# A change to a kernel

A Trainium2 kernel in raw Bass. Each change is traced through the code before it is run; then its result is given, and at the end why.

## The inputs

From the reference program:

~~~python
D_MODEL = 1024
BATCH = 1
SEQ = 1024
DEPTH = 2
CHUNK = 64
Q_BLOCK = 128
RMS_EPS = 1e-6
N_BUCKETS = 32
MAX_DISTANCE = 128
A_HEADS = 4
A_HEAD_DIM = 64
A_V_DIM = 2 * A_HEAD_DIM
A_WIDTH = A_HEADS * A_V_DIM
B_HEADS = 8
B_HEAD_DIM = 64
B_WIDTH = B_HEADS * B_HEAD_DIM
IDX_HEADS = 8
IDX_DIM = 64
TOPK_MAX = 256
BIAS_HEADS = A_HEADS + B_HEADS
L0_WIDTH = A_WIDTH + B_WIDTH
L0_SIZES = (A_HEADS * 2 * A_HEAD_DIM, A_HEADS * 2 * A_HEAD_DIM, A_WIDTH,
            B_WIDTH, B_HEAD_DIM, B_HEAD_DIM,
            IDX_HEADS * IDX_DIM, IDX_DIM, IDX_HEADS,
            L0_WIDTH)
L0_COLS = sum(L0_SIZES)
C_HEADS = 16
C_NOPE = 64
C_ROPE = 32
C_V = 64
Q_LORA = 384
KV_LORA = 256
C_WIDTH = C_HEADS * C_V
ROPE_THETA = 10000.0
L1_SIZES = (Q_LORA, KV_LORA, C_ROPE, C_WIDTH)
L1_COLS = sum(L1_SIZES)
N_EVEN = (DEPTH + 1) // 2
N_ODD = DEPTH // 2
DEPTH_2 = 1
HEAD_DIM = 64
MIX_WIDTH = D_MODEL
ATTN_WIDTH = MIX_WIDTH // 2
FOURIER_WIDTH = MIX_WIDTH - ATTN_WIDTH
Q_PER_KV = 4
def setup_inputs(seed=0):
    out = dict(first_inputs(seed))
    for name, value in second_inputs(seed + 1).items():
        if name != "x":
            out[name + "_2"] = value
    return out
def setup_inputs(seed=0):
    import zlib
    import numpy as np
    out = dict(_drawn_inputs(seed))
    spreads = {}
    factors = {'e_norm': 3.543,
     'e_lam_k1': 5.14,
     'e_lam_q2': 5.408,
     'e_subln': 7.591,
     'o_norm': 8.0,
     'o_q_norm': 8.0,
     'o_kv_norm': 8.0,
     'final_norm': 2.769,
     'rel_bias_2': 4.604,
     'b_ada_2': 3.554,
     'norm_mix_g_2': 8.0,
     'norm_ffn_g_2': 8.0,
     'b_fourier_2': 8.0,
     'q_norm_g_2': 8.0,
     'k_norm_g_2': 8.0,
     'sink_2': 8.0}
    for name, (base, spread) in spreads.items():
        noise = np.random.default_rng([zlib.crc32(name.encode()), seed]).standard_normal(out[name].shape)
        drawn = base * np.exp(spread * noise) if base else spread * noise
        out[name] = __import__('jax').numpy.asarray(drawn.astype(out[name].dtype))
    for name, factor in factors.items():
        out[name] = (out[name] * factor).astype(out[name].dtype)
    return out
~~~

## The kernel

This version passes the check below. Parts that the changes do not touch are left out, as marked.

~~~python
import math
from contextlib import ExitStack
import numpy as np
import concourse.bass as bass
from concourse import mybir
F32 = mybir.dt.float32
F32R = mybir.dt.float32r
I32 = mybir.dt.int32
U32 = mybir.dt.uint32
BF16 = mybir.dt.bfloat16
ALU = mybir.AluOpType
ACT = mybir.ActivationFunctionType
# ... lines 13 to 15 left out
D = 1024
NB = SEQ // P
# ... lines 18 to 32 left out
class Core:
    def __init__(self, nc, ctx):
        self.nc, self.ctx = nc, ctx
        self.scope = ctx
        self.taken = []
    def sb(self, name, shape, dtype=F32):
        return self.scope.enter_context(self.nc.sbuf_tensor(name, shape, dtype))
    def sem(self, name):
        self.taken.append(self.nc.alloc_semaphore(name=name))
        return self.taken[-1]
# ... lines 43 to 52 left out
class Chain:
    def __init__(self, core, name):
        self.sem, self.n, self.eng = core.sem(name), 0, None
# ... lines 56 to 65 left out
class Tables:
    def __init__(self, k, a, t, onehot, band, lamv, lamp):
        self.nc, self.a, self.t, self.onehot, self.band, self.lamv, self.lamp = k.nc, a, t, onehot, band, lamv, lamp
        self.tab1 = k.sb("tab1", [32, 12])
        self.tab2 = k.sb("tab2", [32, 8])
        self.far = k.sb("tab_far", [12, 1])
        self.lamd = k.sb("lamd", [P, 4])
        self.ident_in = k.sem("tb_ident_in")
        self.in_, self.lam_in, self.pe_ = k.sem("tb_in"), k.sem("tb_lam_in"), k.sem("tb_pe")
        self.dot, self.ex, self.ready = k.sem("tb_dot"), k.sem("tb_exp"), k.sem("tb_rows")
        self.link = Chain(k, "tb_chain")
# ... lines 77 to 83 left out
    def load_lambda(self, e):
        for i, n in enumerate(("e_lam_q1", "e_lam_k1", "e_lam_q2", "e_lam_k2")):
# ... lines 86 to 92 left out
        nc, link, ps, rows_ = self.nc, self.link, self.t.ps, self.t.bias_rows
        link.eng = e
# ... lines 95 to 99 left out
        nc, link = self.nc, self.link
# ... lines 101 to 110 left out
        nc, link, neg = self.nc, self.link, self.t.neglam
# ... lines 112 to 114 left out
class Norm:
    BUFS = 3
    def __init__(self, k, tag, t, src, gain, hT, ndim=D, keep=None, banks=range(4), xbuf=None, junk=None):
# ... lines 118 to 126 left out
        self.junk = k.sb(f"{tag}_junk", [P, ndim])[:] if junk is None else junk
# ... lines 128 to 134 left out
        self.scaled = k.sem(f"{tag}_scaled")
        self.turned, self.moved = k.sem(f"{tag}_turned"), k.sem(f"{tag}_moved")
        self.link = Chain(k, f"{tag}_chain")
# ... lines 138 to 146 left out
    def act(self, e, b):
# ... lines 148 to 155 left out
        self.nc.scalar.activation(self.junk, self.X(b), ACT.Square, accum_out=self.stat[:, 0, col]).then_inc(self.squares, 1)
# ... lines 157 to 159 left out
    def dve(self, e):
        for _ in self.dve_steps(e):
            pass
    def dve_steps(self, e):
        nc, link, stat = self.nc, self.link, self.stat
        link.eng = e
        nc.vector.memset(self.eps[:], EPS).then_inc(self.eps_set, 1)
        e.wait_ge(self.g_in, 16)
        for b in range(NB):
            e.wait_ge(self.root, b + 1)
            link(nc.vector.reciprocal(stat[:, 2, b:b + 1], stat[:, 1, b:b + 1]))
            nc.vector.tensor_scalar(self.X(b), self.X(b), stat[:, 2, b:b + 1], None, ALU.mult).then_inc(self.scaled, 1)
# ... lines 172 to 175 left out
    def move(self, e, b):
        for i, (c, n) in enumerate(self.parts):
# ... lines 178 to 182 left out
    def pe(self, e, b):
        e.wait_ge(self.scaled, b + 1)
        for i, (c, n) in enumerate(self.parts):
# ... lines 186 to 192 left out
class SummedNorm:
    BANKS, NG = 4, 2
    def __init__(self, k, tag, t, src, gain, split, whole, xbuf, last, early, mod=None, twice=False, gain_ahead=None):
        self.early, self.ahead = early, gain_ahead
        self.nc, self.t, self.src, self.gain, self.split, self.whole = k.nc, t, src, gain, split, whole
        self.xbuf, self.last, self.mod, self.twice = xbuf, last, mod, twice
        self.x_in = k.sems(f"{tag}_xin", len(xbuf))
        self.gcol = gain_ahead.gain if gain_ahead else k.sb(f"{tag}_g", [P, KD])
        self.eps = k.sb(f"{tag}_eps", [P, 1])
        self.warm = k.sb(f"{tag}_warm", [P, 1])
        self.stat = k.sb(f"{tag}_stat", [P, 3, NB])
        self.g_in, self.eps_set, self.sums = k.sem(f"{tag}_gin"), k.sem(f"{tag}_eps"), k.sem(f"{tag}_sums")
        self.root, self.scaled = k.sem(f"{tag}_root"), k.sem(f"{tag}_scaled")
        self.turned, self.moved = k.sem(f"{tag}_turned"), k.sem(f"{tag}_moved")
        self.highs, self.done = k.sem(f"{tag}_highs"), k.sem(f"{tag}_lows")
        self.link = Chain(k, f"{tag}_chain")
# ... lines 209 to 228 left out
        V, link, t, stat = self.nc.vector, self.link, self.t, self.stat
        link.eng = e
        V.memset(self.eps[:], EPS).then_inc(self.eps_set, 1)
        first, second = t.sums[:, 0, 0:NB], t.sums[:, 1, 0:NB]
# ... lines 233 to 249 left out
    def dve_scale_first(self, e):
        e.wait_ge(self.early, 16)
        self.nc.vector.tensor_scalar(self.X(0), self.X(0), self.stat[:, 1, 0:1], None, ALU.mult).then_inc(self.scaled, 1)
    def act_scale(self, e, b):
        n = len(self.xbuf)
        e.wait_ge(self.x_in[b % n], 16 * (b // n + (b % n > 0)))
        self.nc.scalar.activation(self.X(b), self.X(b), ACT.Copy, scale=self.stat[:, 1, b:b + 1]).then_inc(self.scaled, 1)
    def pe(self, e, b):
        e.wait_ge(self.scaled, b + 1)
# ... lines 259 to 288 left out
class RowSums:
    def __init__(self, k, tag, t, junk, x=None, gain=None, gain_in=None):
        self.nc, self.t, self.junk, self.x, self.gain, self.gain_in = k.nc, t, junk, x, gain, gain_in
        self.squared, self.weighted = k.sem(f"{tag}_rows_squared"), k.sem(f"{tag}_rows_weighted")
    def square(self, out, rows, i, col):
        return self.nc.scalar.activation(out, rows, ACT.Square, accum_out=self.t.sums[:, i, col:col + 1])
    def act(self, e, at, m, i):
        y, col = at.y[m % 2][:], at.order[m]
        if self.gain is None:
            e.wait_ge(at.y_done, m + 1)
            self.square(self.junk[0], y, 0, col).then_inc(self.squared, 1)
# ... lines 300 to 305 left out
    def act_half(self, e, at, i):
# ... lines 307 to 311 left out
        self.square(self.junk[0][:, c], at.y[m % 2][:, c], 0, col)
        if self.gain is not None:
            e.wait_ge(self.weighted, m + i + 1)
            self.square(self.junk[1][:, c], self.x(m)[:, c], 1, col)
    def dve(self, e, at, m):
        if self.gain is not None:
            e.wait_ge(self.gain_in, 16)
            e.wait_ge(at.y_done, m + 1)
            self.nc.vector.tensor_tensor(self.x(m), at.y[m % 2][:], self.gain, ALU.mult).then_inc(self.weighted, 1)
# ... lines 321 to 325 left out
class Strip:
    def __init__(self, kind, n, loads, put, slot=None, tile=None, of=None):
        self.kind, self.n, self.loads, self.put, self.slot, self.tile, self.of = kind, n, loads, put, slot, tile, of
        self.wide = -(-n // P)
        self.groups = {"T": 2 * self.wide, "K": NB, "X": 2}[kind]
# ... lines 331 to 334 left out
class Projection:
    def __init__(self, k, tag, t, hT, kc, strips, wbuf, banks, norm=None, sequence=None):
        self.k, self.t, self.hT, self.kc, self.strips, self.w, self.banks = k, t, hT, kc, strips, wbuf, banks
        self.norm = norm
        self.w_in = k.sems(f"{tag}_win", len(wbuf))
        self.made = k.sem(f"{tag}_made")
        self.put = k.sem(f"{tag}_put")
        self.sequence = sequence or [(i, j) for i, s in enumerate(strips) for j in range(s.groups)]
        self.turn = {item: g for g, item in enumerate(self.sequence)}
        self.slot = [i % 2 if s.slot is None else s.slot for i, s in enumerate(strips)]
        self.end = [1 + max(self.turn[i, j] for j in range(s.groups)) for i, s in enumerate(strips)]
        self.loaded, self.free, seen, free = [], [], [0] * len(wbuf), [0] * len(wbuf)
        for s, slot, end in zip(strips, self.slot, self.end):
            seen[slot] += 16 * len(s.loads)
            self.loaded.append(seen[slot])
            self.free.append(free[slot])
            free[slot] = end
# ... lines 352 to 357 left out
    def sp(self, e, after=(), before=None):
# ... lines 359 to 428 left out
class FirstWeights:
    def __init__(self, k, tag, w, rooms, gain):
        self.w, self.rooms, self.came = w, rooms, k.lasting_sems(f"{tag}_first_in", 2)
        self.gain, self.gain_in = gain, k.lasting_sems(f"{tag}_gain_in", 1)[0]
# ... lines 433 to 436 left out
class SplitProjection(Projection):
    def __init__(self, k, tag, t, strips, wide, raw, banks, norm, high_at, sequence=None, first=None):
        self.first = first
        high = [k.sb(f"{tag}_wh{i}", [P, KD, n], F32R) for i, n in enumerate(wide)]
        Projection.__init__(self, k, tag, t, None, KD, strips, high, banks, norm, sequence)
        self.raw, self.high_at = raw, high_at
        self.low = [k.sb(f"{tag}_wl{i}", [P, KD, n], F32R) for i, n in enumerate(wide)]
        self.raw_in, self.highs, self.lows = k.sems(f"{tag}_raw_in", 2), k.sem(f"{tag}_w_highs"), k.sem(f"{tag}_w_lows")
# ... lines 445 to 465 left out
    def act_high(self, e, i):
# ... lines 467 to 469 left out
        for half in range(2):
            self.act_high_half(e, i, half)
    def act_high_half(self, e, i, half):
        n, slot = self.strips[i].n, self.slot[i]
        if self.first is None:
            e.wait_ge(self.raw_in[half], 16 * (i + 1))
        elif i:
            e.wait_ge(self.raw_in[half], 16 * i)
        else:
            e.wait_ge(self.first.came[half], 16)
        self.k.nc.scalar.activation(self.w[slot][:, half * KD // 2:(half + 1) * KD // 2, 0:n], self.room(i, half),
                                    ACT.Copy).then_inc(self.highs, 1)
    def room(self, i, half):
# ... lines 483 to 486 left out
    def pool_low_first(self, e):
# ... lines 488 to 490 left out
        self.k.nc.gpsimd.tensor_tensor(self.low[0][:, part, 0:n], self.room(0, 1), self.w[0][:, part, 0:n].bitcast(F32),
                                       ALU.subtract).then_inc(self.lows, 1)
    def dve_low_half(self, e, i, half):
        n, slot = self.strips[i].n, self.slot[i]
        part = slice(half * KD // 2, (half + 1) * KD // 2)
        e.wait_ge(self.highs, 2 * i + half + 1)
        self.k.nc.vector.tensor_tensor(self.low[slot][:, part, 0:n], self.room(i, half),
                                       self.w[slot][:, part, 0:n].bitcast(F32), ALU.subtract).then_inc(self.lows, 1)
    def dve_rows(self, e):
        norm = self.norm
        norm.dve_roots(e)
        norm.dve_scale_first(e)
        if self.first is not None:
            self.dve_low_half(e, 0, 0)
        for b in range(NB):
            norm.dve_move(e, b)
            if b < 2 and self.first is None:
                self.dve_low_half(e, 0, b)
            norm.dve_low(e, b)
            if b in (5, 6):
# ... lines 511 to 521 stand in the diff
        elif len(item) == 1:
            self.norm.act_high(e, item[0])
            if item[0] + 2 < NB:
                self.norm.act_scale(e, item[0] + 2)
        else:
            self.act_group(e, *item)
        if item in self.high_at:
            self.act_high(e, self.high_at[item])
    def pe_group(self, e, i, j):
        s, g, slot = self.strips[i], self.turn[i, j], self.slot[i]
        bank = self.banks[g % len(self.banks)]
        e.wait_ge(self.norm.done, s.needs(j))
        if g >= len(self.banks):
            e.wait_ge(self.put, g - len(self.banks) + 1)
        for c in range(KD):
            if c % (KD // 2) == 0:
# ... lines 538 to 546 left out
            for n, (lhs, rhs) in enumerate(products):
# ... lines 548 to 569 left out
class GateTurnedSpill:
    def __init__(self, k, tag, gateT_d, tile=None):
        self.nc = k.nc
        self.tile = tile or [k.sb(f"{tag}_g{i}", [P, 512])[:] for i in range(2)]
        self.ready = k.sem(f"{tag}_gready")
        self.stored = k.lasting_sems(f"{tag}_gst", 2)
        self.gateT_d = gateT_d
# ... lines 577 to 594 left out
class Map:
    def __init__(self, lhsT, rhs, width, adds, sink=None, stage=None):
        self.lhsT, self.rhs, self.width, self.adds, self.sink, self.stage = lhsT, rhs, width, adds, sink, stage
class Pair:
    def __init__(self, block, maps, values, chunk=None, joined=False, out=None, after=None):
        self.block, self.maps, self.values, self.chunk, self.joined = block, maps, values, chunk, joined
        self.out, self.after = out, after
        self.width = maps[0].width
        self.nk = self.width // P
        self.groups = [(c, min(4, self.nk - c)) for c in range(0, self.nk, 4)]
        self.sides = (0,) if joined else (0, 1)
class Turn:
    def __init__(self, n, engine, moved, slot, used):
        self.n, self.bank, self.engine, self.moved, self.slot, self.used = n, 4 + n % 2, engine, moved, slot, used
class PairAttention:
    def __init__(self, k, tag, t, pairs, scale, tiled, lhs_out, w_out, w_in, gate_in, add_end, q_ready=None, mover=None,
# ... lines 611 to 617 left out
        sb, sem = k.sb, k.sem
# ... lines 619 to 638 left out
        self.link = Chain(k, f"{tag}_dve_chain")
# ... lines 640 to 642 left out
        for u, pair in enumerate(pairs):
# ... lines 644 to 719 left out
    def pe_sum(self, e, u):
# ... lines 721 to 728 left out
        for g, (c, n) in enumerate(pair.groups):
# ... lines 730 to 882 left out
        nc, link, st, pair = self.k.nc, self.link, self.stat, self.pairs[u]
# ... lines 884 to 886 left out
        S, top, far = self.S(u, side), st[:, 0, s], None
# ... lines 888 to 913 left out
        nc, link, st, pair = self.k.nc, self.link, self.stat, self.pairs[u]
# ... lines 915 to 960 left out
        self.link.eng = e
# ... lines 962 to 1014 left out
class OutSplit:
    FIRST = KD // 2
    def __init__(self, k, t, first, fixed, still):
        self.nc, self.t = k.nc, t
        self.first_high, self.first_low = first
        self.fixed, (self.fixed_h, self.fixed_l) = fixed, still
        scope = k.scope
        self.high = k.sb("w_woh", [P, KD // 2, D], F32R)
        with ExitStack() as under:
            k.scope = under
            self.raw = k.sb("w_wo_raw", [P, KD // 2, D])
        k.scope = scope
        self.low = k.sb("w_wol", [P, KD // 2, D], F32R)
        self.mix_h, self.mix_l = (k.sb(f"w_mix{part}", [P, KD // 2, P], F32R) for part in "hl")
        self.raw_in, self.highs, self.lows = k.sems("w_raw_in", 2), k.sem("w_wo_highs"), k.sem("w_wo_lows")
        self.mix_highs, self.mix_lows = k.sem("w_mix_highs"), k.sem("w_mix_lows")
        self.fixed_highs, self.fixed_lows, self.fixed_used = k.sem("w_fixed_highs"), k.sem("w_fixed_lows"), k.sem("w_fixed_used")
# ... lines 1032 to 1034 left out
    def pe(self, e, n, h, c):
        first = c < self.FIRST
# ... lines 1037 to 1044 left out
        for part, (x, w) in enumerate(((xh, wh), (xh, wl), (xl, wh))):
# ... lines 1046 to 1068 left out
    def dve(self, e, at, u):
        if u < KD // 2:
            e.wait_ge(self.highs, u + 1)
            self.nc.vector.tensor_tensor(self.low[:, u, :], self.raw[:, u, :], self.high[:, u, :].bitcast(F32), ALU.subtract).then_inc(self.lows, 1)
        elif u % at.per == 0:
            self.dve_mix(e, at, u // at.per - 1)
        if u % at.per == at.per - 1:
            n = u // at.per
            e.wait_ge(self.fixed_highs, n + 1)
            self.nc.vector.tensor_tensor(self.fixed_l[:], self.fixed(at.order[n]), self.fixed_h[:].bitcast(F32), ALU.subtract).then_inc(self.fixed_lows, 1)
class RowLogits:
    TURN, COL, CONST = 2, 384, 256
    def __init__(self, k, a, t, gain, y):
# ... lines 1082 to 1092 left out
        self.junk, self.warm = k.sb("r_junk", [P, D]), k.sb("r_warm", [P, 1])
        self.g_in, self.ready, self.routed, self.squared = (k.sem(f"r_{n}") for n in ("g_in", "ready", "routed", "squared"))
        self.turned, self.act_moved, self.dve_moved = k.sem("r_turned"), k.sem("r_act_moved"), k.sem("r_dve_moved")
        self.link = Chain(k, "r_gain_chain")
# ... lines 1097 to 1104 left out
        self.link.eng = e
# ... lines 1106 to 1179 left out
    def square(self, e, b, part=slice(0, D), col=None):
        e.wait_ge(self.squared, b)
        col = self.place(b) if col is None else col
        return self.nc.scalar.activation(self.junk[:, part], self.y[b][:, part], ACT.Square, accum_out=self.t.sums[:, 1, col:col + 1])
# ... lines 1184 to 1201 left out
        for i in range(2):
            e.wait_ge(self.turned, i + 1)
            self.nc.scalar.activation(*self.moved(NB - 2, i, i), ACT.Copy).then_inc(self.act_moved, 1)
        self.square(e, NB - 2).then_inc(self.squared, 1)
        self.nc.scalar.activation(self.warm[:], self.t.ident[:, 0:1], ACT.Sqrt)
        e.wait_ge(self.turned, 3)
        self.nc.scalar.activation(*self.moved(NB - 1, 2, 0), ACT.Copy).then_inc(self.act_moved, 1)
        self.square(e, NB - 1, slice(0, 512))
        e.wait_ge(*at.ended(1))
        self.square(e, NB - 1, slice(512, D), NB)
    def dve_end(self, e):
        e.wait_ge(self.turned, 4)
        self.nc.vector.tensor_copy(*self.moved(NB - 1, 3, 1)).then_inc(self.dve_moved, 1)
def offset_bias(tensor_ap, heads, first, n):
    return bass.AP(tensor_ap.tensor, heads[0] * P * REL_LEN + REL_ZERO - first,
# ... lines 1217 to 1223 stand in the diff
    SEL_AT[_b] = _at
    _at += (_b + 1) * P
SEL_LEN = _at
EARLY0, EARLY1 = 1664, 776
def layer0(k, a, t):
    with ExitStack() as persist:
        k.scope = persist
        t.bias_rows = k.sb("bias_rows", [P, REL_LEN])
        with ExitStack() as first:
            k.scope = first
            early = IndexRoom(k)
        k.scope = persist
        kaT = k.sb("kaT", [P, A_HEADS, SEQ])
        qbT = k.sb("qbT", [P, B_HEADS // 2, SEQ])
        qaT = k.sb("qaT", [P, A_HEADS, SEQ])
# ... lines 1239 to 1242 left out
        sel = k.sb("sel", [P, SEL_LEN])
        with ExitStack() as proj:
            k.scope = proj
            gate = layer0_project(k, a, t, early, qaT, kaT, va, qbT, kb, vw, sel, bias)
        return layer0_attend(k, a, t, qaT, kaT, va, qbT, kb, vw, sel, bias, gate)
class IndexRoom:
    def __init__(self, k):
        self.qiT = k.sb("qiT", [P, 4, SEQ])
        self.ki = k.sb("ki", [P, 1, SEQ])
        self.turned = k.sb("l0_turned", [P, SEQ])
        self.relu = [k.sb(f"l0_relu{i}", [P, SEQ]) for i in range(2)]
        self.slot = [k.sb(f"l0_w2{part}", [P, KD, 256], F32R) for part in "hl"]
        self.key_high = k.sb("l0_wkh", [P, KD, 72], F32R)
        self.eps, self.warm = k.sb("n0_eps", [P, 1]), k.sb("n0_warm", [P, 1])
        self.stat = k.sb("n0_stat", [P, 3, NB])
        k.sb("l0_kb_rest", [P, SEQ - KD * 72 - 40])
        self.x = [k.sb(f"l0_x{i}", [P, D]) for i in range(2)]
        self.key_low = k.sb("l0_wkl", [P, KD, 72], F32R)
# ... lines 1261 to 1273 stand in the diff
        for j, b in enumerate(self.blocks):
            self.link.note(self.nc.vector.tensor_scalar(self.junk[j], self.score(sel, b), least(j), 0.0, op, ALU.add,
                                                        accum_out=self.count[:, j:j + 1]))
        self.link.wait()
    def dve(self, sel):
        nc, link = self.nc, self.link
        value = lambda j: self.value[:, j:j + 1]
        self.reach(sel, lambda j: 0.0, ALU.is_ge)
        link(nc.vector.tensor_scalar(self.turn, self.count, TOPK - 0.5, -1.0, ALU.is_lt, ALU.mult))
        link(nc.vector.tensor_scalar(self.key, self.turn, 1 << 30, None, ALU.bitwise_xor))
        for bit in reversed(range(31)):
            self.reach(sel, value, ALU.is_ge)
            link(nc.vector.tensor_scalar(self.turn, self.count, TOPK - 0.5, float(1 << bit), ALU.is_lt, ALU.mult))
            link(nc.vector.scalar_tensor_tensor(self.key, self.turn, 1 << bit >> 1, self.key, ALU.bitwise_xor, ALU.bitwise_xor))
        self.reach(sel, value, ALU.is_gt)
        link(nc.vector.tensor_scalar(self.least, self.count, -2.0, 2.0 * TOPK, ALU.mult, ALU.add))
        for j, b in enumerate(self.blocks):
            score, same, over = self.score(sel, b), self.junk[j], self.room[:, 0:(b + 1) * P]
# ... lines 1292 to 1295 left out
            nc.vector.tensor_scalar(score, score, NEG, None, ALU.mult).then_inc(self.found, 1)
class SplitNorm:
    NG = 2
    def __init__(self, k, t, src, gain, room):
        self.nc, self.t, self.src, self.gain, self.x = k.nc, t, src, gain, room.x
        self.gains, self.junk = room.relu[0][:], room.turned[:]
        self.split = [k.sb(f"l0_hT{part}", [P, KD, SEQ], F32R) for part in "hl"]
        self.eps, self.warm, self.stat = room.eps, room.warm, room.stat
        self.x_in = k.sems("n0_xin", len(self.x))
        self.g_in, self.eps_set, self.squares, self.root = k.sem("n0_gin"), k.sem("n0_eps"), k.sem("n0_sq"), k.sem("n0_root")
        self.scaled, self.turned = k.sem("n0_scaled"), k.sem("n0_turned")
        self.highs, self.done = k.sem("n0_highs"), k.sem("n0_lows")
        self.link = Chain(k, "n0_chain")
# ... lines 1309 to 1317 left out
    def act_square(self, e, b):
# ... lines 1319 to 1325 left out
        self.nc.scalar.activation(self.junk, self.X(b), ACT.Square, accum_out=self.stat[:, 0, col]).then_inc(self.squares, 1)
# ... lines 1327 to 1329 left out
    def dve_scale(self, e, b):
# ... lines 1331 to 1334 left out
        self.nc.vector.scalar_tensor_tensor(self.X(b), self.X(b), self.stat[:, 2, b:b + 1], self.gains,
                                            ALU.mult, ALU.mult).then_inc(self.scaled, 1)
    def pe(self, e, b):
        e.wait_ge(self.scaled, b + 1)
# ... lines 1339 to 1360 left out
class SplitStrips:
    BANKS = range(4, 8)
    def __init__(self, k, t, norm, strips, slots, raw, own, sequence):
        self.k, self.t, self.norm, self.strips, self.slots, self.raw = k, t, norm, strips, slots, raw
        self.turn = {item: g for g, item in enumerate(sequence)}
        weighted = [i for i, s in enumerate(strips) if s.kind != "X"]
        self.place = {i: n for n, i in enumerate(weighted)}
        self.room = {i: n for n, i in enumerate(i for i in weighted if i not in own)}
        self.own = own
        self.earlier = {i: max((x for x in self.room if x < i), default=None) for i in self.room}
        end = [1 + max(self.turn[i, j] for j in range(s.groups)) for i, s in enumerate(strips)]
        self.free = {i: max((end[x] for x in weighted if x < i and strips[x].slot == strips[i].slot), default=0) for i in weighted}
        self.raw_in, self.own_in = k.sems("l0_raw_in", 2), k.sem("l0_own_in")
        self.made, self.put, self.highs, self.lows = (k.sem(f"l0_{n}") for n in ("made", "put", "w_highs", "w_lows"))
# ... lines 1375 to 1386 left out
    def act_high(self, e, i):
# ... lines 1388 to 1390 left out
        for half in range(2):
# ... lines 1392 to 1394 left out
            else:
                e.wait_ge(self.raw_in[half], 16 * (self.room[i] + 1))
# ... lines 1397 to 1403 left out
    def pe_group(self, e, i, j):
# ... lines 1405 to 1417 left out
        for c in range(KD):
# ... lines 1419 to 1429 left out
            for n, (lhs, rhs) in enumerate(products):
# ... lines 1431 to 1436 left out
class GateStrips:
    def __init__(self, k, tile, gateT_d):
        self.nc, self.tile, self.gateT_d = k.nc, tile, gateT_d
        self.ready, self.stored = k.sem("l0_gready"), k.lasting_sems("l0_gst", 2)
# ... lines 1441 to 1455 left out
            e.dma_start(self.gateT_d[4 * half:4 * half + 4, :, c, :].rearrange("j p n -> p j n"),
                        self.tile[n % 2].rearrange("p (j n) -> p j n", n=P)).then_inc(self.stored[n % 2], 16)
    def wait_stored(self, e):
        for i in range(2):
            e.wait_ge(self.stored[i], 16 * NB)
def layer0_project(k, a, t, early, qaT, kaT, va, qbT, kb, vw, sel, bias):
    nc = k.nc
    qiT, ki, relu = early.qiT, early.ki, early.relu
    W = a["e_w_in"][0]
    col = lambda c, n: [(0, W[:, c:c + n])]
    tables = Tables(k, a, t, sel[0:32, 0:REL_LEN], sel[0:8, REL_LEN:2 * REL_LEN], sel[:, 1024:1280].rearrange("p (i n) -> p i n", n=A_DIM), sel[:, 1280:1344])
    norm = SplitNorm(k, t, a["x"][0], a["e_norm"], early)
    slots = [[k.sb(f"l0_w{i}{part}", [P, KD, 256], F32R) for part in "hl"] for i in range(2)]
    slots += [early.slot, [early.key_high, early.key_low]]
    raw = [k.sb(f"l0_raw{i}", [P, KD // 2, 256]) for i in range(2)]
# ... lines 1471 to 1477 stand in the diff
    b_in, rel_out, weighed = k.sem("l0_bias_in"), k.sems("l0_rel_out", 2), k.sem("l0_weighed")
    work = [(b, h) for b in SEL_BLOCKS for h in range(8)]
    def rows_to_dram(e):
        e.wait_ge(tables.ready, 2)
        e.dma_start(t.rel_rows_d[0:12], t.bias_rows[0:12, :]).then_inc(rows_sent, 16)
        e.dma_start(t.rel_rows_d[12:20], t.bias_rows[32:40, :]).then_inc(rows_sent, 16)
    def spread_rows(e, n):
        table, h = divmod(4 * n, 12)
        e.wait_ge(rows_sent, 32)
        e.dma_start((t.rel1_d, t.rel2_d)[table][h:h + 4],
                    t.rel_rows_d[4 * n:4 * n + 4, :].unsqueeze(1).broadcast_to([4, P, REL_LEN])).then_inc(rel_out[table], 16)
    def rows_out(e):
        e.wait_ge(rows_sent, 32)
    VA0, KI, QI0, QI1, VA1, KB, QA0, QA1, G0, G1, KA0, KA1, QB0, QB1, G2, G3, WI, VB = range(18)
    strips = [
# ... lines 1493 to 1497 left out
        Strip("T", P, col(2048, P), put_twice(nc, kb, 64, early.turned), 2),
# ... lines 1499 to 1509 left out
        Strip("X", 64, [], put_turned(nc, vw, 0, 64), 2, early.turned, KB),
# ... lines 1511 to 1528 left out
    pr = SplitStrips(k, t, norm, strips, slots, raw, {KI: early.key_raw}, [x for what, x in sequence if what == "group"])
    def dve_add(e, n):
        score, part = sel[:, SEL_AT[SMALL]:SEL_AT[SMALL] + (SMALL + 1) * P], relu[n % 2][:, 0:(SMALL + 1) * P]
        e.wait_ge(cut, n + 1)
        if n == 0:
            e.wait_ge(pr.put, pr.turn[WI, 0] + 1)
            link(nc.vector.tensor_scalar(minus[:], vw[:, SMALL, 64:72], -1.0, None, ALU.mult))
            nc.vector.tensor_scalar(score, part, minus[:, 0:1], None, ALU.mult).then_inc(used, 1)
        else:
            e.wait_ge(used, n)
            nc.vector.scalar_tensor_tensor(score, part, minus[:, n:n + 1], score, ALU.mult, ALU.add).then_inc(used, 1)
# ... lines 1540 to 1545 left out
        nc.scalar.activation(part, part, ACT.Copy, scale=vw[:, b, 64 + h:65 + h]).then_inc(weighed, 1)
    def pool_add(e, n):
        b, h = work[n]
        score, part = sel[:, SEL_AT[b]:SEL_AT[b] + (b + 1) * P], relu[n % 2][:, 0:(b + 1) * P]
# ... lines 1550 to 1555 left out
    with ExitStack() as s:
        block = s.enter_context(nc.Block())
        @block.sync
        def _(e):
# ... lines 1560 to 1573 left out
            rows_to_dram(e)
            pr.load(e, VA1)
            pr.load(e, KB)
            pr.load(e, QA0)
            for n, i in enumerate((QA1, G0, G1, KA0)):
                spread_rows(e, n)
                pr.load(e, i)
            spread_rows(e, 4)
            gate.store(e, 0)
            pr.load(e, KA1)
            gate.store(e, 1)
            pr.load(e, QB0)
            pr.load(e, QB1)
            pr.load(e, G2)
            pr.load(e, G3)
# ... lines 1589 to 1595 stand in the diff
        @block.gpsimd
        def _(e):
            for what, n in sequence:
                if what == "high":
                    pr.pool_low(e, n)
                if what == "logits" and n >= 8:
                    if n == 8:
                        e.wait_ge(tables.ready, 2)
                        e.wait_ge(tables.dot, 1)
                    pool_add(e, n)
            e.wait_ge(b_in, 16)
            nc.gpsimd.memset(bias[0:CHUNK, :, P + CHUNK:2 * P], NEG)
            e.wait_ge(rel_out[1], 32)
        @block.tensor
        def _(e):
# ... lines 1611 to 1667 left out
        def _(e):
            link.eng = norm.link.eng = e
            ROUNDS = lambda b: (P if b == SMALL else TOPK) // 8
            def hide(b):
                width = (b + 1) * P
                score = sel[:, SEL_AT[b]:SEL_AT[b] + width]
                e.wait_ge(used, 8 * (SEL_BLOCKS.index(b) + 1))
                link(nc.vector.memset(score[0:64, width - CHUNK:width], -NEG if b == SMALL else NEG))
                return score
            def top_k(b):
                score, few = hide(b), b == SMALL
                line = score[:, ::-1] if few else score
                for _ in range(ROUNDS(b)):
                    link(nc.vector.max(best[:], line))
                    link(nc.vector.match_replace(line, best[:], line, TAKEN))
                link(nc.vector.tensor_scalar(score, score, TAKEN / 2, NEG, ALU.is_lt if few else ALU.is_gt, ALU.mult))
            nc.vector.memset(norm.eps[:], EPS).then_inc(norm.eps_set, 1)
            norm.dve_scale(e, 0)
            norm.dve_scale(e, 1)
            for b in range(NB):
                norm.dve_low(e, b)
                if b == 0:
                    tables.dve_rows(e)
                if b + 2 < NB:
                    norm.dve_scale(e, b + 2)
            tables.dve_dots(e)
            for n in range(8):
                dve_add(e, n)
# ... lines 1696 to 1706 stand in the diff
    with ExitStack() as scope:
        k.scope = scope
        wo = k.sb("l0_wo", [P, KD, D])
        xb = [k.sb(f"l0_xb{i}", [P, D]) for i in range(2)]
        gT = k.sb("l0_gT", [P, KD, P])
        subln = k.sb("l0_subln", [P, 1])
        sq = k.sb("l0_sq", [P, A_V])
        ms = k.sb("l0_ms", [P, 4, A_HEADS])
        w_in, gain_in = k.sem("l0_wo_in"), k.sem("l0_subln_in")
        x_in = k.sems("l0_x_in", 2)
        g_in = k.sems("l0_g_in", 2)
        squared, done, gained, ops = k.sem("l0_squared"), k.sem("l0_pool_done"), k.sem("l0_gained"), 0
        order = [0, NB - 1, *range(1, NB - 1)]
        early = k.lasting_sems("l0_early", 1)[0]
        def near(h, b):
# ... lines 1722 to 1751 left out
        for n, b in enumerate(order):
# ... lines 1753 to 1759 left out
            for c in range(B_HEADS // 2):
                maps = []
                for i, r in enumerate(halves):
                    adds = [near(A_HEADS + 2 * c + i, b)]
                    if b in SEL_AT:
                        adds.append((0, sel[:, SEL_AT[b]:SEL_AT[b] + w]))
# ... lines 1766 to 1776 left out
        first = FirstWeights(k, "l1", a["o_w_in"][0][:, 0:n], first_rooms, t.next_gain)
# ... lines 1778 to 1780 left out
        def _(e):
# ... lines 1782 to 1786 left out
            for n, b in enumerate(order):
# ... lines 1788 to 1796 left out
            e.dma_start(early_rows, t.x1_d[order[0] * P:(order[0] + 1) * P, :]).then_inc(early, 16)
# ... lines 1798 to 1821 left out
        at.early, at.early_rows, at.first = early, early_rows, first
        return at
def layer1(k, a, t, before):
    nc = k.nc
    KQ, KK = Q_LORA // P, KV_LORA // P
    with ExitStack() as persist:
# ... lines 1828 to 1832 left out
        early = Ahead(k, a, raw)
        with ExitStack() as proj:
            k.scope = proj
            gate = layer1_project(k, a, t, proj, lat, qlT, klT, raw, early, before)
        k.scope = persist
        return layer1_attend(k, a, t, lat, qlT, klT, raw, gate, early)
class Ahead:
    def __init__(self, k, a, raw):
        self.nc, self.a = k.nc, a
        self.cos, self.sin = (k.sb(f"h_{n}", [P, NB, C_ROPE // 2]) for n in ("cos", "sin"))
        self.c = k.sb("ada_c", [P, KD])
        flat = [x[:].rearrange("p c n -> p (c n)") for x in raw]
        self.wqr = flat[0][:, 0:3 * 512].rearrange("p (c n) -> p c n", n=512)
        self.wv = flat[1].rearrange("p (c n) -> p c n", n=C_HEADS * C_V)
        self.rope_in, self.wqr_in, self.wv_in = k.sem("h_rope_in"), k.sem("h_wqr_in"), k.sem("h_wv_in")
        self.c_in, self.silu = k.sem("ada_c_in"), k.sem("ada_silu")
# ... lines 1849 to 1863 left out
def layer1_project(k, a, t, scope, lat, qlT, klT, raw, early, before):
# ... lines 1865 to 1871 left out
    norm = SummedNorm(k, "n1", t, t.x1_d, a["o_norm_col"], hT, whole, [before.early_rows, *xbuf], before.order[NB - 1], before.early,
# ... lines 1873 to 1875 left out
    nq = Norm(k, "nq", t, None, a["o_q_norm_col"], qlT, Q_LORA, lat[:, :, 0:Q_LORA], junk=flat[1][:, 0:Q_LORA])
    nkv = Norm(k, "nkv", t, None, a["o_kv_norm_col"], klT, KV_LORA, lat[:, :, Q_LORA:Q_LORA + KV_LORA], junk=flat[1][:, 512:512 + KV_LORA])
# ... lines 1878 to 1885 left out
    with ExitStack() as s:
        block = s.enter_context(nc.Block())
        @block.sync
        def _(e):
# ... lines 1890 to 1892 left out
            early.load_tables(e)
            gate.store(e, 0)
            e.wait_ge(pr.lows, 2 * G1 + 1)
            early.load_rope_weights(e)
            e.wait_ge(pr.lows, 2 * G1 + 2)
            early.load_value_weights(e)
# ... lines 1899 to 1926 left out
        def _(e):
# ... lines 1928 to 1939 left out
            early.act(e)
    return gate
class Modulation:
    PARTS = 16
    BANK, COL = 6, 256
    def __init__(self, k, a, t, early):
        self.nc, self.t, self.W, self.bias = k.nc, t, a["w_ada_2"][0], a["b_ada_2_col"]
        self.n = 6 * D // self.PARTS
        self.steps = self.PARTS * KD // 2
        self.w = [k.sb(f"ada_w{i}", [P, 2, self.n]) for i in range(2)]
        self.acc = [k.sb(f"ada_acc{i}", [P, self.n]) for i in range(2)]
        self.c, self.silu = early.c, early.silu
        self.b_col = k.sb("ada_bcol", [P, 6 * KD])
        self.ones = k.sb("ada_ones", [P, 1])
        self.w_in = k.sems("ada_in", 2)
        self.done, self.ops = k.sem("ada_done"), 0
        self.b_in, self.one = k.sem("ada_b_in"), k.sem("ada_one")
        self.whole, self.summed = k.sem("ada_whole"), k.sem("ada_summed")
# ... lines 1958 to 1996 left out
    def dve(self, e):
        e.wait_ge(self.b_in, 16)
        e.wait_ge(self.summed, self.PARTS)
        self.nc.vector.tensor_tensor(self.t.mod[:], self.t.ps[:, self.BANK, self.COL:self.COL + 6 * KD], self.b_col[:], ALU.add)
class HeadPairs:
    def __init__(self, k, a, t, lat, qlT, klT, raw, gate, early):
        self.k, self.nc, self.a, self.t, self.gate = k, k.nc, a, t, gate
        self.cos, self.sin, self.rope_in, self.wqr_in, self.wv_in = early.cos, early.sin, early.rope_in, early.wqr_in, early.wv_in
        sb, sem = k.sb, k.sem
        flat = lambda x: x[:].rearrange("p c n -> p (c n)")
        room, self.qlT, self.klT = flat(lat), qlT, klT
        self.lat = lat
        ql, kl, raw0, raw1 = flat(qlT), flat(klT), flat(raw[0]), flat(raw[1])
        self.p = [room[:, i * SEQ:(i + 1) * SEQ] for i in range(4)]
        self.rot = room[:, 0:4 * 2 * P].rearrange("p (i n) -> p i n", i=4)
        self.gT = room[:, 4 * SEQ:5 * SEQ].rearrange("p (j n) -> p j n", n=P)
        self.over = [room[:, 5 * SEQ + i * P:5 * SEQ + (i + 1) * P] for i in range(2)]
# ... lines 2014 to 2021 left out
        self.room = [raw0[:, 0:D], raw0[:, D:2 * D], raw1[:, 0:D], raw1[:, D:2 * D]]
        self.x = self.room[2:]
# ... lines 2024 to 2058 left out
        self.y_stored, self.early = k.lasting_sems("h_y_stored", 2), k.lasting_sems("h_early", 1)[0]
        self.early_rows, self.order = raw0[:, EARLY1:EARLY1 + D], list(range(NB))
        self.link = Chain(k, "h_dve_chain")
# ... lines 2062 to 2121 left out
    def load_wo(self, e, i):
# ... lines 2123 to 2126 left out
        e.dma_start(self.room[i % 4], self.a["o_w_o"][0][i * P:(i + 1) * P, :]).then_inc(self.wo_in[i % 4], 16)
    def sp(self, e):
# ... lines 2129 to 2150 left out
        for m in range(NB):
# ... lines 2152 to 2157 left out
            if m == 1:
                e.dma_start(self.early_rows, t.x2_d[0:P, :]).then_inc(self.early, 16)
    def group_bank(self, g):
        return g % 4 if g < 22 else 6 + g % 2
    def pe_group(self, e, g, products):
# ... lines 2163 to 2167 left out
        for i, (lhs, rhs) in enumerate(products):
# ... lines 2169 to 2190 left out
    def pe_project(self, e, f, bank):
# ... lines 2192 to 2196 left out
        if i < 4:
# ... lines 2198 to 2200 left out
            for j in range(n):
                wh, wl = (self.w_split[:, 2 * (c % 2) + part, (first + j) * P:(first + j + 1) * P] for part in range(2))
                for m, (lhs, rhs) in enumerate(((wh, xh), (wh, xl), (wl, xh))):
# ... lines 2204 to 2210 left out
    def pe_scores(self, e, u):
# ... lines 2212 to 2224 left out
        for n, (c0, c1) in enumerate(parts):
            for i, (lhs, rhs) in enumerate(products):
# ... lines 2227 to 2245 left out
    def pe_sum(self, e, u, ada):
# ... lines 2247 to 2254 left out
        for g, (c, m) in enumerate(self.groups(u)):
# ... lines 2256 to 2265 left out
    def pe_out(self, e, m, h, chunks=range(NB)):
# ... lines 2267 to 2271 left out
        for c in chunks:
# ... lines 2273 to 2275 left out
            for i, (lhs, rhs) in enumerate(((mh, wh), (mh, wl), (ml, wh))):
# ... lines 2277 to 2374 left out
    def act_square(self, of, i, col, cols=None):
        junk = self.t.ps[:, 4 - 4 * i:6 - 4 * i, :].rearrange("p b n -> p (b n)")[:, cols] if cols else self.t.ps[:, 4:6, :].rearrange("p b n -> p (b n)")
        return self.nc.scalar.activation(junk, of, ACT.Square, accum_out=self.t.sums[:, i, col:col + 1])
# ... lines 2378 to 2494 left out
    def rotate(self, x, c, s, out, tmp):
        V, link, h = self.nc.vector, self.link, C_ROPE // 2
        x1, x2 = x[:, :, 0:h], x[:, :, h:]
        for i, (y, z) in enumerate(((x1, c), (x2, s), (x1, s))):
# ... lines 2499 to 2503 left out
        V, link, st = self.nc.vector, self.link, self.stat
# ... lines 2505 to 2550 left out
        self.link.eng = e
# ... lines 2552 to 2630 left out
    def pool(self, e, ada):
# ... lines 2632 to 2637 left out
        for i in range(NB):
# ... lines 2639 to 2641 left out
            pool.tensor_copy(self.wo[0][i], self.room[i % 4]).then_inc(self.wo_high, 1)
            e.wait_ge(self.wo_high, i + 1)
            pool.tensor_tensor(self.wo[1][i], self.room[i % 4], self.wo[0][i].bitcast(F32), ALU.subtract).then_inc(self.wo_low, 1)
        for i in range(52, ada.steps):
            ada.step(e, i)
def layer1_attend(k, a, t, lat, qlT, klT, raw, gate, early):
    with ExitStack() as scope:
        k.scope = scope
        at = HeadPairs(k, a, t, lat, qlT, klT, raw, gate, early)
        ada = Modulation(k, a, t, early)
# ... lines 2652 to 2669 left out
class ModulationRows:
    NM = 6 * KD
    def __init__(self, k, t):
        self.nc, self.t = k.nc, t
        self.m_row = k.sb("mod_rows", [self.NM, P])
        self.turned, self.moved, self.out = (k.sem(f"mod_{n}") for n in ("turned", "moved", "out"))
# ... lines 2676 to 2685 left out
def mixing(k, a, t, ufT, qtok, gain, before):
    with ExitStack() as persist:
# ... lines 2688 to 2697 left out
        room = [x[:].rearrange("p c n -> p (c n)") for x in raw]
        bd = [x.rearrange("p (q i n) -> p q i n", q=4, i=2) for x in (room[0][:, 0:1024], room[0][:, 1024:2048], room[1][:, 0:1024])]
        with ExitStack() as inner:
            k.scope = inner
            mixing_project(k, a, t, inner, before, ufT, qtok, v, qT, kk, raw, bd, room[1][0:64, 1024:1792], bcol)
# ... lines 2703 to 2718 left out
def mixing_project(k, a, t, scope, before, ufT, qtok, v, qT, kk, raw, bd, small, bcol):
# ... lines 2720 to 2722 left out
    norm = SummedNorm(k, "nm", t, t.x2_d, a["norm_mix_g_2_col"], hT,
                      [ufT[:, i, :].rearrange("p (c n) -> p c n", n=P) for i in (1, 2)],
                      [before.early_rows, *(qT[:, i, :] for i in (0, 1, 3)), *(kk[:, i, :] for i in range(2))], before.order[NB - 1], before.early,
# ... lines 2726 to 2745 left out
    chan = small[:, 0:2 * P].rearrange("p (i n) -> p i n", n=P)
    wf = small[:, 2 * P:2 * P + 512]
# ... lines 2748 to 2750 left out
    link = Chain(k, "f_chain")
# ... lines 2752 to 2826 left out
    def _(e):
        link.eng = e
# ... lines 2829 to 2839 left out
        for x, parts in zip(bd, (((0, 1.0), (1, 1.0)), ((1, -1.0), (0, 1.0)), ((1, 1.0), (0, -1.0)))):
            for i, (of, sign) in enumerate(parts):
# ... lines 2842 to 2863 left out
def fourier_stage(k, a, t, ufT, yfT, bd, bcol, load_next, next_out, router):
    nc, ps = k.nc, t.ps
    PAIRS, QUARTER = 4, SEQ // 4
    with ExitStack() as scope:
# ... lines 2868 to 2878 left out
        def _(e):
            for i, n in enumerate(("c_seq_cos", "c_seq_sin")):
# ... lines 2881 to 2891 left out
        def _(e):
            def channels(p):
                for r in range(4):
# ... lines 2895 to 2898 left out
                    for b in range(2):
                        for i, (j, x) in enumerate(terms):
# ... lines 2901 to 2946 left out
def window_attend(k, a, t, yfT, qT, kk, v, keep, bias, first, g1, sink, w_in, b_in, router):
    nc = k.nc
    with ExitStack() as scope:
# ... lines 2950 to 2952 left out
        scaled, normed = k.sem("w_scaled"), k.sem("w_normed")
        pairs = []
        for b in range(NB):
# ... lines 2956 to 2958 left out
            for c in range(W_HEADS // 2):
                kv = 2 * c // (W_HEADS // W_KV)
                maps = []
                for i, h in enumerate((2 * c, 2 * c + 1)):
# ... lines 2963 to 2966 left out
        def add_end(e, b, y):
            nc.gpsimd.tensor_tensor(y[:], y[:], g1[:], ALU.mult).then_inc(scaled, 1)
            e.wait_ge(scaled, b + 1)
# ... lines 2970 to 3025 left out
def experts(k, a, t, ufT, qtok, gain, keep, at):
    with ExitStack() as persist:
# ... lines 3028 to 3031 left out
        room = qtok[:].rearrange("p c n -> p (c n)")
        gathered = k.sem("x_gathered")
        def gather(x):
            k.nc.gpsimd.indirect_dma_start(room[:, 0:D], None, t.xn_d, bass.IndirectOffsetOnAxis(ap=token[:, x:x + 1], axis=0)).then_inc(gathered, 16)
        router_stage(k, a, t, keep, at, gate_w, token, weights, gather)
        weights.raw.append(ufT[:].rearrange("p c n -> p (c n)").rearrange("p (k n) -> p k n", n=FF))
        expert_stage(k, a, t, gate_w, token, gain, weights, room, gather, gathered)
class ExpertWeights:
# ... lines 3040 to 3042 left out
    def __init__(self, k, a):
        self.nc = k.nc
        self.mats = [a["w_gate_2"][0], a["w_up_2"][0], a["w_down_2"][0]]
        self.N = 6 * EXPERTS
        self.raw = [k.sb(f"x_raw{i}", [P, self.HK, FF])[:] for i in range(self.SLOTS)]
        self.k = k
        self.w = [[k.sb(f"x_w{i}{part}", [P, self.HK, FF], F32R) for part in "hl"] for i in range(self.SLOTS)]
        self.w_in = k.sems("x_w_in", self.RAWS)
        self.high_made = k.sem("x_w_high")
        self.split = k.sem("x_w_split")
        self.used = k.sem("x_w_used")
# ... lines 3054 to 3083 left out
def router_stage(k, a, t, keep, at, gate_w, token, weights, gather):
    nc, ps = k.nc, t.ps
    E, HALF = EXPERTS, NB // 2
    with ExitStack() as scope:
# ... lines 3088 to 3099 left out
        x_out, summed, root, scaled = k.sem("r_x_out"), k.sem("r_summed"), k.sem("r_root"), k.sem("r_scaled")
        sub, ex, soft, turned, chosen, listed, told = (k.sem(f"c_{n}") for n in ("sub", "exp", "soft", "turned", "chosen", "listed", "told"))
        link = Chain(k, "r_chain")
# ... lines 3103 to 3113 left out
        def _(e):
            for b in range(NB):
                e.wait_ge(scaled, b + 1)
# ... lines 3117 to 3135 left out
        def _(e):
# ... lines 3137 to 3142 left out
            for b in range(NB):
                i = RowLogits.place(b)
                nc.scalar.activation(keep[b], keep[b], ACT.Copy, scale=stat[:, 1, i:i + 1]).then_inc(scaled, 1)
# ... lines 3146 to 3183 left out
def expert_stage(k, a, t, gate_w, token, gain, weights, room, gather, gathered):
# ... lines 3185 to 3190 left out
    with ExitStack() as scope:
        k.scope = scope
        xg, h, yo = (room[:, i * D:(i + 1) * D] for i in range(3))
        xf = room[:, 3 * D:4 * D].rearrange("p (c n) -> p c n", n=P)
# ... lines 3195 to 3200 left out
        small, scattered = k.sem("x_small"), k.sem("x_scattered")
# ... lines 3202 to 3208 left out
        def _(e):
            e.dma_start(g2[:], t.mod_d[5 * D:6 * D].unsqueeze(0).broadcast_to([P, D])).then_inc(small, 16)
# ... lines 3211 to 3244 left out
        def _(e):
# ... lines 3246 to 3263 left out
            def chunk(x, lhs, m, bank, i, c):
                n = weights.at(x, m) + i
                high, low = w[n % SLOTS]
                for j, (l, r) in enumerate(((lhs[0], high), (lhs[0], low), (lhs[1], high))):
# ... lines 3268 to 3305 left out
            def last_down():
                n = weights.at(LAST, DOWN)
                e.wait_ge(silu, LAST + 1)
                for half in range(2):
                    cols = slice(half * 512, (half + 1) * 512)
                    for i in range(2):
# ... lines 3312 to 3314 left out
                        for c in range(HK):
                            for j, (l, r) in enumerate(((last_hT[0], high), (last_hT[0], low), (last_hT[1], high))):
# ... lines 3317 to 3381 left out
        def _(e):
# ... lines 3383 to 3409 left out
            def result(x):
# ... lines 3411 to 3413 left out
                else:
                    e.wait_ge(small, 16)
# ... lines 3416 to 3479 left out
    norm = 1 / math.sqrt(64 * SEQ)
# ... lines 3481 to 3523 left out
~~~

## The check

Each version is built for the chip and then run in the instruction-level simulator with its race detector on. The run must end, and the outputs must be finite and agree with the reference within bounds. A version can fail by a data race, a semaphore race, a deadlock, NaN or inf, wrong values, a read of memory that it has not written, or a refusal by the build. The simulator fills memory that was never written with NaN and refuses most reads of bytes that still belong to an earlier tile. The race detector takes semaphore waits and drains, with what follows from them, as order. Queue order serves between TensorE's matmuls and transposes, except in the row-tile case below; on another engine it does not order a compute instruction's write after an earlier compute instruction's read, whatever the distance. It also counts as data races, when nothing orders them, two engines on one PSUM bank and 32-partition quadrant, reads included; two matmuls from different row tiles of one tiling mode into one bank and quadrant; and two Pool instructions in which different Q7 cores both read or both write the same 16 partitions, the cores being counted from each operand's start partition. A wait on an engine's compute instruction covers its earlier compute instructions. Most reads of SBUF or PSUM bytes last written under another tensor's name are refused, padding included.

## Change 1, to the kernel above

~~~diff
--- before.py
+++ after.py
@@ -511,11 +511,13 @@
                 self.dve_low_half(e, 1, b - 5)
     def act_item(self, e, item):
         if item == (0,):
-            self.act_high_half(e, 0, 0)
             if self.first is not None:
+                self.act_high_half(e, 0, 0)
                 self.act_high_half(e, 0, 1)
+            self.norm.act_scale(e, 1)
+            if self.first is None:
+                self.act_high_half(e, 0, 0)
             self.norm.act_high(e, 0)
-            self.norm.act_scale(e, 1)
             if self.first is None:
                 self.act_high_half(e, 0, 1)
             self.norm.act_scale(e, 2)
@@ -1217,7 +1219,7 @@
                    [[REL_LEN - 1, P], [P * REL_LEN, len(heads)], [1, n]])
 SEL_BLOCKS = range(TOPK // P, NB)
 SMALL = TOPK // P
-BY_BITS = (NB - 2, NB - 1)
+BY_BITS = ((NB - 4, NB - 3), (NB - 2, NB - 1))
 SEL_AT = {}
 _at = 0
 for _b in SEL_BLOCKS:
@@ -1261,13 +1263,13 @@
         self.x.append(self.relu[1])
         self.key_raw = self.ki[:, 0, 0:KD * 72].rearrange("p (k n) -> p k n", n=72)
 class Threshold:
-    def __init__(self, k, blocks, link, junk, room, small):
+    def __init__(self, k, blocks, link, junk, room, small, found):
         self.nc, self.link, self.blocks, self.room = k.nc, link, blocks, room
         n, at = len(blocks), [sum((b + 1) * P for b in blocks[:j]) for j in range(len(blocks) + 1)]
         self.junk = [junk[:, at[j]:at[j + 1]] for j in range(n)]
         self.count, self.least, turn, key = (small[:, i * n:i * n + n] for i in range(4))
         self.turn, self.key, self.value = turn.bitcast(I32), key.bitcast(I32), key
-        self.found = k.sem("l0_found")
+        self.found = found
     def score(self, sel, b):
         return sel[:, SEL_AT[b]:SEL_AT[b] + (b + 1) * P]
     def reach(self, sel, least, op):
@@ -1471,7 +1473,8 @@
     gate = GateStrips(k, [t.bias_rows[:], k.sb("l0_gate", [P, 512])[:]], t.gateT_d)
     link = Chain(k, "l0_dve")
     best, minus = k.sb("l0_best", [P, 8]), k.sb("l0_minus", [P, 8])
-    threshold = Threshold(k, BY_BITS, link, early.x[0][:, 16:].bitcast(BF16), early.x[1], minus)
+    found = k.sem("l0_found")
+    thresholds = [Threshold(k, blocks, link, early.x[0][:, 16:].bitcast(BF16), early.x[1], minus, found) for blocks in BY_BITS]
     last_sel = sel[:, SEL_AT[NB - 1]:SEL_AT[NB - 1] + SEQ]
     logits, cut, used = k.sem("l0_logits"), k.sem("l0_relu"), k.sem("l0_relu_used")
     rows_sent = k.sem("l0_rows_sent")
@@ -1589,7 +1592,7 @@
             e.wait_ge(rel_out[0], 48)
             e.wait_ge(norm.turned, NB * norm.NG)
             e.wait_ge(pr.made, pr.turn[KI, 1] + 1)
-            e.wait_ge(threshold.found, len(BY_BITS))
+            e.wait_ge(found, sum(map(len, BY_BITS)))
             e.dma_start(bias[:, :, :], offset_bias(t.rel1_d, range(12), P, 2 * P)).then_inc(b_in, 16)
             gate.store(e, 2)
             gate.store(e, 3)
@@ -1696,11 +1699,14 @@
             top_k(SMALL)
             tables.dve_lambda(e)
             for b in SEL_BLOCKS[1:]:
-                if b not in BY_BITS:
+                if b < BY_BITS[0][0]:
                     top_k(b)
-            for b in BY_BITS:
-                hide(b)
-            threshold.dve(sel)
+            for n, threshold in enumerate(thresholds):
+                for b in threshold.blocks:
+                    hide(b)
+                if n:
+                    e.wait_ge(found, len(BY_BITS[0]))
+                threshold.dve(sel)
     return gate
 def layer0_attend(k, a, t, qaT, kaT, va, qbT, kb, vw, sel, bias, gate):
     nc = k.nc
~~~

### Trace

1. The diff, hunk by hunk.
 - `act_item`, item `(0,)`: `norm.act_scale(e, 1)` moves ahead of `norm.act_high(e, 0)`. With `first` set, both weight halves still come first. Without it, half 0 now follows the scale. Touched: `X(1)`, `stat[:, 1, 1:2]`, semaphores `scaled`, `x_in`, `highs`.
 - `BY_BITS` becomes `((4, 5), (6, 7))`.
 - `Threshold` takes `found` as an argument.
 - Two `Threshold` objects share `early.x[0][:, 16:]` as bf16, `early.x[1]` and `minus`.
 - SP waits for `found` at 4 instead of 2.
 - DVE: `top_k` handles only block 3 after `SMALL`. Then come two rounds of hide plus threshold, the second behind `found >= 2`.

2. Room of the new `Threshold(4, 5)`. Widths are 640 and 768, so `at` is 0, 640, 1408. The junk view holds 1008 * 2 = 2016 bf16 columns, and the old pair needs 1920. `room[:, 0:(b+1)*P]` needs 768 of 1024. `small` with n = 2 takes columns 0:2, 2:4, 4:6 and 6:8 of `minus` [P, 8]. All fit, and no tensor is added.

3. Can junk of round 0 land on rows the norm still uses? Round 0 now starts at `used >= 32` rather than 48, so it is earlier. The last users of `x[0]` and `x[1]` are the norm's transposes. DVE ran all eight `dve_low` calls before `tables.dve_dots`, on the chain of `highs` made from turned blocks; the body of `dve_low` is left out. The index work still running on Pool uses `relu[n % 2]`, which is `x[2]` at most, and `sel` of blocks 6 and 7. No printed user of `x[0]` or `x[1]` remains.

4. Is `minus` still being read by `dve_add`? `dve_add(7)` increments `used` to 8, and `hide(SMALL)` waits for 8 before anything else. The following waits for 24 (block 4, index 2) and 32 (block 5) are larger. Closed.

5. From round 0 to round 1. The last instruction of each block, `tensor_scalar(score, score, NEG, ...).then_inc(found, 1)`, is unlinked. `hide(6)` and `hide(7)` wait for `used` 40 and 48 and write disjoint stretches of `sel`. Then `e.wait_ge(found, len(BY_BITS[0]))` is a wait for 2, and a wait on an engine's compute instruction covers its earlier compute instructions. Junk, room and `minus` are therefore free for the second `reach`.

6. Counting `found`: 2 blocks + 2 blocks = 4, all on DVE, and `sum(map(len, BY_BITS))` = 4. The DVE wait for 2 can be met only by round 0, since round 1 comes behind it. SP's bias DMA, which is what comes to those bytes later, stands behind all 4. Could SP be stuck? Finding 2 blocks formerly needed `used` 48 too, so no new cycle arises.

7. Values: every row of block 4 sees at least 576 keys and those of block 5 at least 704, so a 256th value exists. The search starts from a sign turn of 0 or -1. The positive start 0x40000000 clears bit 30 and sets 29 when the count is short. The negative start 0xBFFFFFFF does the mirror. It does not depend on block width. The tie lines are partly left out and are the same for all four blocks.

8. Now the ACT hunk. Old order for `(0,)`: weight half or halves, `norm.act_high(e, 0)`, `act_scale(e, 1)`. The new order puts `act_scale(e, 1)` ahead of `norm.act_high(e, 0)`. Its whole body is printed: `e.wait_ge(self.x_in[b % n], ...)`, for b = 1 the value 16, and then `activation(self.X(b), ..., scale=self.stat[:, 1, b:b + 1]).then_inc(self.scaled, 1)`. It waits only for its rows' DMA.

9. Who writes `stat[:, 1, :]`? `dve_rows` runs `norm.dve_roots(e)` and then `dve_scale_first`, which reads `stat[:, 1, 0:1]` on DVE. The name and the pattern of `Norm` (ACT root, DVE reciprocal) point to a DVE write after `root`. The body is left out. What gave ACT that order before? `norm.act_high(0)` stands behind PE's transposes of block 0, through DVE's move of them. PE's `e.wait_ge(self.scaled, b + 1)` with b = 0 is met by `dve_scale_first`, which follows the reciprocals on DVE. That chain ended before `act_scale(1)`. It now stands after it.

10. Does anything else on ACT supply the edge? With `first`, `act_high_half` waits for `first.came[half]`, a DMA semaphore. Without it, nothing printed in `act_item` precedes the scale. ACT's own root precedes DVE's reciprocal, so it cannot cover it. Unless a left-out ACT line waits for the DVE result, the read of `stat[:, 1, 1:2]` and the DVE write are unordered.

11. The semaphore: `scaled` is incremented by DVE for block 0 and by ACT for block 1. PE's wait for 1 could formerly be met only by DVE, as ACT's increment came after the turned block 0. Now ACT's increment may arrive first, since `dve_scale_first` also waits for `early`. PE would then transpose `X(0)` while DVE scales it. That is a semaphore race and a data race on `X(0)`.

12. Can the move deadlock? The x rows of block 1 have their own buffer and DMA, and `act_scale(1)` needs nothing from PE. The run goes on.

13. Weighing. The threshold hunks close on `found >= 2` and on `found` 4. The ACT hunk removes the only printed order between DVE's row factors and ACT's scale of block 1, and between the two increments of `scaled`. The read of `stat` precedes ACT's increment, so the data race should be met before the semaphore race. The remaining doubt is a left-out wait in ACT's root code. The forecast is a data race in the layer-1 norm, on `stat[:, 1, 1:2]`.

Verdict before the run: it fails with a data race (chance of passing: 21 in 100).

### Result

The version failed with a data race.

~~~text
RaceCondition: Single-core race (core 0)
READ(n1_stat) without proper synchronization with prior op WRITE(n1_stat) which is DVE instruction #1306, but this READ is only synchronized with DVE instructions through #1305.
Prior Instruction I-8582 : DVE Reciprocal wait:S[n1_root]>=1 out=[dt.float32@n1_stat_set+8:[[24, 128], [1, 8]]] in=[dt.float32@n1_stat_set:[[24, 128], [1, 8]]]  update:S[n1_chain]++1
Current Instruction I-9802 : ACT Activation wait:S[n1_xin1]>=16 out=[dt.float32@n1_x1_set:[[1024, 128], [1, 1024]]] in=[dt.float32@n1_x1_set:[[1024, 128], [1, 1024]], 0, dt.float32@n1_stat_set+9:[[24, 128], [1, 1]], 0] func=ActivationFunctionType.Copy  update:S[n1_scaled]++1
~~~

## Trying a fix

Steps 9 and 10 found this fault: I-8582 is the Reciprocal, DVE #1306, that writes columns 0 to 7 of `stat[:, 1, :]` (offset 8, count 8). I-9802 is `act_scale(e, 1)`, reading offset 9 behind only `n1_xin1` >= 16. Its DVE order ends at #1305.

~~~diff
--- before.py
+++ after.py
@@ -515,4 +515,5 @@
                 self.act_high_half(e, 0, 0)
                 self.act_high_half(e, 0, 1)
+            e.wait_ge(self.norm.scaled, 1)
             self.norm.act_scale(e, 1)
             if self.first is None:
~~~

Count 1 of `scaled` can come only from `dve_scale_first`, behind the reciprocals on DVE, so the wait orders the read of `stat`. ACT's increment then follows the one that PE's first wait counts, which closes step 11 too. DVE reaches that point without anything ACT does later in the item, so no cycle is visible. Both users of `act_item` get the wait. A left-out line or the outputs after the threshold change remain as risks. Chance of passing: 89 in 100.

The patched version passed the check.

The run confirms that the patched version passes the check, in both uses of the row norm; it was not run on a chip. The patch cures the fault and keeps every hunk of the change. Against the change as made, it gives up one overlap: ACT's scale of block 1, with what follows it on ACT, now also stands behind DVE's scale of block 0, and so behind `early`, which the read of the factors alone would not need but the order of the increments of `scaled` does. The forecast's freedom from a cycle rested partly on the left-out body of `dve_roots`, and the run bears it out.

## Why change 1 failed

The deciding rule comes from the check and the code. The Trainium skill's architecture overview says that engines are ordered only through semaphores and that unsynced access is a real hazard. Before the change, `act_high(e, 0)` likely supplied the order, though its body is left out. A chip could scale block 1 by an unwritten factor; this is not run.

The trace in hindsight. The trace's forecast was right, and by the real cause. Steps 8 to 10 decided it, and they hold: the printed body of `act_scale` waits only for `x_in`, and nothing printed before it gives ACT the DVE write.

Steps 9 and 10 rested on left-out bodies (`dve_roots`, `act_high`, ACT's root code). The message settles both doubts: the writer is a DVE Reciprocal behind `n1_root`, and no hidden ACT wait covers it. Step 11's second fault was not reported; by the code it is real, and the patched version lacks it. Steps 2 to 7, on the threshold rounds, are supported by the pass, since the patched version keeps those hunks, though no run tested them alone.

To carry over. When an instruction is moved ahead of another on the same engine, list the order the overtaken one's waits supplied, and check that the moved one's own waits, or waits that still stand ahead of it, cover every operand, its per-partition scale included. Where it increments a semaphore that another engine also increments, check for each wait that does not count its increment that the increment is ordered after the wait or after the increments that the wait counts.
